# A change to a kernel

A Trainium2 kernel in Tile. Each change is traced through the code before it is run; then its result is given, and at the end why.

## The reference

~~~python
import math
import jax, jax.numpy as jnp
from jax import lax
import numpy as np
D_MODEL = 1024
BATCH = 1
SEQ = 512
DEPTH = 2
HEAD_DIM = 64
MIX_WIDTH = D_MODEL
FOURIER_WIDTH = MIX_WIDTH // 2
N_HEADS = (MIX_WIDTH - FOURIER_WIDTH) // HEAD_DIM
N_KV_HEADS = 2
KV_GROUP = N_HEADS // N_KV_HEADS
WINDOW = 128
BLOCK = 128
ROPE_THETA = 10000.0
D_FF = 2816
CONV_WIDTH = 3
EPS = 1e-6
Q_COLS = N_HEADS * HEAD_DIM
KV_COLS = N_KV_HEADS * HEAD_DIM
IN_COLS = FOURIER_WIDTH + Q_COLS + 2 * KV_COLS
kernel_name = "hybrid_fourier_swa_convffn_encoder"
def rmsnorm(x, g):
    xf = x.astype(jnp.float32)
    y = xf * lax.rsqrt(jnp.mean(xf * xf, axis=-1, keepdims=True) + EPS)
    return (y * g.astype(jnp.float32)).astype(x.dtype)
def rope(x):
    s, d = x.shape[1], x.shape[-1]
    inv_freq = 1.0 / (ROPE_THETA ** (jnp.arange(0, d, 2, dtype=jnp.float32) / d))
    ang = jnp.arange(s, dtype=jnp.float32)[:, None] * inv_freq[None, :]
    cos = jnp.cos(ang)[None, :, None, :]
    sin = jnp.sin(ang)[None, :, None, :]
    xf = x.astype(jnp.float32)
    x1, x2 = xf[..., : d // 2], xf[..., d // 2:]
    return jnp.concatenate([x1 * cos - x2 * sin, x2 * cos + x1 * sin], axis=-1).astype(x.dtype)
def fourier_mix(u, w_f, b_f):
    f = jnp.fft.fft2(u.astype(jnp.float32), axes=(1, 2), norm="ortho").real.astype(u.dtype)
    return f @ w_f + b_f
def windowed_gqa(q, k, v, sink):
    b, s, _, d = q.shape
    nb = s // BLOCK
    qb = q.reshape(b, nb, BLOCK, N_KV_HEADS, KV_GROUP, d)
    pad = ((0, 0), (BLOCK, BLOCK), (0, 0), (0, 0))
    kp, vp = jnp.pad(k, pad), jnp.pad(v, pad)
    kb = jnp.concatenate([kp[:, i * BLOCK: i * BLOCK + s].reshape(b, nb, BLOCK, N_KV_HEADS, d) for i in range(3)], axis=2)
    vb = jnp.concatenate([vp[:, i * BLOCK: i * BLOCK + s].reshape(b, nb, BLOCK, N_KV_HEADS, d) for i in range(3)], axis=2)
    scores = jnp.einsum("bnqkgd,bnjkd->bnkgqj", qb, kb).astype(jnp.float32) / math.sqrt(d)
    blk = jnp.arange(nb)[:, None]
    qpos = blk * BLOCK + jnp.arange(BLOCK)[None, :]
    kpos = blk * BLOCK - BLOCK + jnp.arange(3 * BLOCK)[None, :]
    valid = (kpos[:, None, :] >= 0) & (kpos[:, None, :] < s) & (jnp.abs(qpos[:, :, None] - kpos[:, None, :]) <= WINDOW)
    scores = jnp.where(valid[None, :, None, None], scores, jnp.finfo(jnp.float32).min)
    sink_col = jnp.broadcast_to(sink.astype(jnp.float32).reshape(1, 1, N_KV_HEADS, KV_GROUP, 1, 1), scores.shape[:-1] + (1,))
    probs = jax.nn.softmax(jnp.concatenate([scores, sink_col], axis=-1), axis=-1)[..., :-1]
    out = jnp.einsum("bnkgqj,bnjkd->bnqkgd", probs.astype(v.dtype), vb)
    return out.reshape(b, s, N_HEADS * d)
def dwconv_centred(h, w, bias):
    hp = jnp.pad(h, ((0, 0), (1, 1), (0, 0)))
    return hp[:, :-2] * w[0] + hp[:, 1:-1] * w[1] + hp[:, 2:] * w[2] + bias
def setup_inputs(seed: int = 0) -> dict:
    key = jax.random.key(seed)
    ks = jax.random.split(key, 16)
    f32 = jnp.float32
    res_scale = (2.0 * DEPTH) ** -0.5
    def nrm(k, shape, scale):
        return jax.random.normal(k, shape, f32) * scale
    return {
        "x": nrm(ks[0], (BATCH, SEQ, D_MODEL), 1.0),
        "norm1": 1.0 + nrm(ks[1], (DEPTH, D_MODEL), 0.02),
        "w_in": nrm(ks[2], (DEPTH, D_MODEL, IN_COLS), D_MODEL ** -0.5),
        "w_fourier": nrm(ks[3], (DEPTH, FOURIER_WIDTH, FOURIER_WIDTH), FOURIER_WIDTH ** -0.5),
        "b_fourier": nrm(ks[4], (DEPTH, FOURIER_WIDTH), 0.02),
        "q_norm": 1.0 + nrm(ks[5], (DEPTH, HEAD_DIM), 0.02),
        "k_norm": 1.0 + nrm(ks[6], (DEPTH, HEAD_DIM), 0.02),
        "sink": nrm(ks[7], (DEPTH, N_HEADS), 0.5),
        "g_fourier_out": 1.0 + nrm(ks[8], (DEPTH, FOURIER_WIDTH), 0.02),
        "g_attn_out": 1.0 + nrm(ks[9], (DEPTH, Q_COLS), 0.02),
        "w_o": nrm(ks[10], (DEPTH, MIX_WIDTH, D_MODEL), MIX_WIDTH ** -0.5 * res_scale),
        "norm2": 1.0 + nrm(ks[11], (DEPTH, D_MODEL), 0.02),
        "w_up": nrm(ks[12], (DEPTH, D_MODEL, 2 * D_FF), D_MODEL ** -0.5),
        "conv_w": nrm(ks[13], (DEPTH, CONV_WIDTH, 2 * D_FF), CONV_WIDTH ** -0.5),
        "conv_b": nrm(ks[14], (DEPTH, 2 * D_FF), 0.02),
        "w_down": nrm(ks[15], (DEPTH, D_FF, D_MODEL), D_FF ** -0.5 * res_scale),
    }
def reference(x, norm1, w_in, w_fourier, b_fourier, q_norm, k_norm, sink, g_fourier_out, g_attn_out, w_o, norm2, w_up, conv_w, conv_b, w_down):
    b, s, _ = x.shape
    for l in range(DEPTH):
        h = rmsnorm(x, norm1[l])
        p = h @ w_in[l]
        u = p[..., :FOURIER_WIDTH]
        q = p[..., FOURIER_WIDTH:FOURIER_WIDTH + Q_COLS].reshape(b, s, N_HEADS, HEAD_DIM)
        k = p[..., FOURIER_WIDTH + Q_COLS:FOURIER_WIDTH + Q_COLS + KV_COLS].reshape(b, s, N_KV_HEADS, HEAD_DIM)
        v = p[..., FOURIER_WIDTH + Q_COLS + KV_COLS:].reshape(b, s, N_KV_HEADS, HEAD_DIM)
        y_f = fourier_mix(u, w_fourier[l], b_fourier[l])
        q = rope(rmsnorm(q, q_norm[l]))
        k = rope(rmsnorm(k, k_norm[l]))
        y_a = windowed_gqa(q, k, v, sink[l])
        mix = jnp.concatenate([rmsnorm(y_f, g_fourier_out[l]), rmsnorm(y_a, g_attn_out[l])], axis=-1)
        x = x + mix @ w_o[l]
        h = rmsnorm(x, norm2[l])
        up = dwconv_centred(h @ w_up[l], conv_w[l], conv_b[l])
        gate, val = up[..., :D_FF], up[..., D_FF:]
        x = x + (jax.nn.silu(gate) * val) @ w_down[l]
    return x
_drawn_inputs = setup_inputs
def setup_inputs(seed=0):
    import zlib
    import numpy as np
    out = dict(_drawn_inputs(seed))
    spreads = {}
    factors = {'norm1': 3.169,
     'b_fourier': 3.3,
     'q_norm': 6.724,
     'k_norm': 7.362,
     'sink': 8.0,
     'g_fourier_out': 6.714,
     'g_attn_out': 5.834,
     'norm2': 5.515,
     'conv_b': 5.217}
    for name, (base, spread) in spreads.items():
        noise = np.random.default_rng([zlib.crc32(name.encode()), seed]).standard_normal(out[name].shape)
        drawn = base * np.exp(spread * noise) if base else spread * noise
        out[name] = __import__('jax').numpy.asarray(drawn.astype(out[name].dtype))
    for name, factor in factors.items():
        out[name] = (out[name] * factor).astype(out[name].dtype)
    return out
~~~

## The kernel

This version passes the check below.

~~~python
import math
from contextlib import nullcontext
import concourse.bass as bass
import concourse.tile as tile
from concourse import mybir
from concourse.masks import make_identity
F32 = mybir.dt.float32
F32R = mybir.dt.float32r
I32 = mybir.dt.int32
AF = mybir.ActivationFunctionType
ALU = mybir.AluOpType
AX = mybir.AxisListType
PSUM = bass.MemoryType.PSUM
P = 128
D = 1024
S = 512
L = 2
HD = 64
NH = 8
NKV = 2
KT = D // P
NB = S // P
FW = 512
NF = FW // P
DFF = 2816
FT = DFF // P
EPS = 1e-6
NEG = -1.0e30
NWARM = 10
RATE, STEP0 = 1, 12
FFN_BANKS = ("mm", "mm", "mm", "av", "sc", "sc")
GROUPS = [(0, 8), (8, 8), (16, 6)]
def encoder_kernel(tc, t):
    nc = tc.nc
    ctxs = []
    def pool(**kw):
        cm = tc.tile_pool(**kw)
        ctxs.append(cm)
        return cm.__enter__()
    cp = pool(name="const", bufs=1)
    wp = pool(name="weights", bufs=3)
    tp = pool(name="temps", bufs=2)
    sp = pool(name="small", bufs=2)
    ps = pool(name="psum", bufs=2, space=PSUM)
    dp = pool(name="scratch", bufs=1, space=bass.MemoryType.DRAM)
    uid = [0]
    nps = [0]
    def nm(s):
        uid[0] += 1
        return f"{s}_{uid[0]}"
    def f(x):
        return x.bitcast(F32)
    BANKS = {"mm": 3, "sc": 2, "tp": 2, "av": 1}
    TEMPS = {"act": (1024, 8), "m4": (1024, 5), "slab": (1024, 4), "pT": (2560, 2),
             "tA": (512, 6), "tF": (512, 6), "sq": (512, 2), "praw": (1024, 1)}
    def psum(tag="mm"):
        return ps.tile([P, 512], F32, tag=tag, name=nm("ps"), bufs=BANKS[tag])
    def temp(n, tag, dt=F32):
        size, bufs = TEMPS[tag]
        return tp.tile([P, size], dt, tag=tag, name=nm(tag), bufs=bufs)[:, :n]
    def pair(tag, n=512):
        return temp(2 * n, tag, F32R).rearrange("p (s q) -> p s q", s=2)
    def halves(z):
        return [z[:, s, :] for s in range(2)]
    def act(out, in_, func=AF.Copy, **kw):
        return nc.scalar.activation(out, in_, func, **kw)
    def tt(out, a, b, op, eng=None):
        return (eng or nc.vector).tensor_tensor(out, a, b, op=op)
    def stt(out, a, s, b, op0, op1):
        return nc.vector.scalar_tensor_tensor(out=out, in0=a, scalar=s, in1=b, op0=op0, op1=op1)
    def split(hi, lo, src, scale=None, eng=None):
        if scale is None:
            act(hi, src)
            tt(lo, src, f(hi), ALU.subtract, eng)
        else:
            act(hi, src, scale=scale)
            stt(lo, src, scale, f(hi), ALU.mult, ALU.subtract)
    def put(dst, src, scale=None):
        if len(dst) == 2:
            split(dst[0], dst[1], src, scale=scale)
        else:
            act(dst[0], src, scale=1.0 if scale is None else scale)
    def mm3(out, a, b, start, stop, after=None, **kw):
        with tc.issue_after(after) if after is not None else nullcontext():
            if len(a) == 1:
                nc.tensor.matmul(out, a[0], b[0], start=start, stop=stop, **kw)
                return
            nc.tensor.matmul(out, a[0], b[0], start=start, stop=False, **kw)
            nc.tensor.matmul(out, a[1], b[0], start=False, stop=False, **kw)
            nc.tensor.matmul(out, a[0], b[1], start=False, stop=stop, **kw)
    def wtile():
        return wp.tile([P, 1024], F32, tag="wraw", name=nm("wraw"))
    def wload(src, n, raw=None):
        raw = wtile() if raw is None else raw
        nc.sync.dma_start(raw[:, :n], src)
        return raw[:, :n]
    def wsplit(raw, eng=None, hi_eng=None):
        hi = wp.tile([P, 512], F32R, tag="whi", name=nm("whi"), bufs=5)
        lo = wp.tile([P, 512], F32R, tag="wlo", name=nm("wlo"), bufs=5)
        n = raw.shape[-1]
        if hi_eng is None:
            act(hi[:, :n], raw)
        else:
            hi_eng.tensor_copy(hi[:, :n], raw)
        tt(lo[:, :n], raw, f(hi)[:, :n], ALU.subtract, eng)
        return hi, lo
    def wchunks(src, n, step=512, eng=None):
        raw = wload(src, n)
        return [wsplit(raw[:, c:min(c + step, n)], eng) for c in range(0, n, step)]
    kept = {}
    def presplit(l):
        late = []
        def keep(key, src):
            n = src.shape[-1]
            two = [temp(n, "tA", F32R) for _ in range(2)]
            split(two[0], two[1], src)
            kept[key] = [dp.tile([P, n], F32, tag=f"{key}{s}", name=nm("kept")) for s in range(2)]
            store()
            late.append(lambda: [nc.sync.dma_start(o, f(z)) for o, z in zip(kept[key], two)])
        def store():
            while late:
                late.pop()()
        def cols(src, n, step):
            def load():
                raw = temp(1024, "praw")
                nc.sync.dma_start(raw[:, :n], src)
                return [raw[:, c:c + step] for c in range(0, n, step)]
            return load
        def prepare(kind, raw):
            if kind == "u":
                return fold_wu(raw)
            return fold_wf(raw) if kind == "f" else raw
        jobs = []
        for grp in (1, 0):
            for kk in range(KT // 2):
                jobs.append((cols(t["w_qkv"][l, grp, kk], 768, 384), [f"qkv{grp}{2 * kk + i}" for i in range(2)]))
        for kk in range(KT // 2):
            jobs.append((lambda kk=kk: load_wu(l, kk, temp(1024, "praw")), [f"u{2 * kk + i}" for i in range(2)]))
        for j in range(NF):
            jobs.append((lambda j=j: [load_wf(l, j, temp(1024, "praw"))], [f"f{j}"]))
        for half in range(2):
            for mp in range(KT // 2):
                jobs.append((cols(t["w_o"][l, half, :, mp * 1024:(mp + 1) * 1024], 1024, 512),
                             [f"o{half}{2 * mp + i}" for i in range(2)]))
        got = jobs[0][0]()
        for n, (_, keys) in enumerate(jobs):
            for i, key in enumerate(keys):
                keep(key, prepare(key[0], got[i]))
                if i == len(keys) - 1 and n + 1 < len(jobs):
                    got = jobs[n + 1][0]()
                yield
        store()
        while True:
            yield
    def fetch(key, n=512):
        w = [wp.tile([P, 512], F32R, tag=z, name=nm(z), bufs=5) for z in ("whi", "wlo")]
        for o, z in zip(w, kept[key]):
            nc.sync.dma_start(f(o)[:, :n], z)
        return w
    def rsqrt(ssq, n, inv, tag, bufs=2):
        v, r = [sp.tile([P, n], F32, tag=tag + z, name=nm(tag + z), bufs=bufs) for z in "vr"]
        nc.vector.tensor_scalar(v, ssq, inv, EPS, op0=ALU.mult, op1=ALU.add)
        if n <= NB:
            nc.gpsimd.tensor_tensor(r, v, mhalf[:, :1].to_broadcast([P, n]), op=ALU.pow)
            return r
        q = sp.tile([P, n], F32, tag=tag + "q", name=nm(tag + "q"), bufs=bufs)
        it = sp.tile([P, n], I32, tag=tag + "i", name=nm(tag + "i"), bufs=bufs)
        nc.vector.tensor_scalar(it, v.bitcast(I32), 1, None, op0=ALU.logical_shift_right)
        nc.vector.tensor_scalar(r.bitcast(I32), it, -1, float(0x5F3759DF), op0=ALU.mult, op1=ALU.add)
        for _ in range(3):
            tt(q, r, r, ALU.mult)
            stt(q, q, -0.5, v, ALU.mult, ALU.mult)
            stt(r, q, 1.5, r, ALU.add, ALU.mult)
        return r
    def col_rstd(acc, inv, tag="tp"):
        pt = psum(tag)
        for b in range(NB):
            nc.tensor.matmul(pt[:, 2 * b:2 * b + 2], acc[:, b * P:(b + 1) * P], ones2, start=True, stop=True)
        return rsqrt(pt[:, 0:2 * NB:2], NB, inv, "n")
    def row_rstd(r, tag="tp"):
        pt = psum(tag)
        for b in range(NB):
            nc.tensor.matmul(pt[:, b * P:(b + 1) * P], r[:, b:b + 1].to_broadcast([P, P]), ident, start=True, stop=True)
        rb = cp.tile([P, 512], F32, tag="rb", name=nm("rb"), bufs=2)
        act(rb, pt)
        return rb
    pa = cp.tile([P, 72], F32, tag="pa", name="pa")
    nc.sync.dma_start(pa, t["pa"])
    x = [cp.tile([P, 512], F32, tag=f"x{k}", name=f"x{k}") for k in range(KT)]
    first_w = []
    for k in range(KT):
        nc.sync.dma_start(x[k], t["xT"][k])
        if k % 2 == 0 and k < 6:
            first_w.append(wload(t["w_qkv"][0, 1, k // 2], 768))
    pb = cp.tile([P, 1248], F32, tag="pb", name="pb")
    nc.sync.dma_start(pb, t["pb"])
    pos = [0]
    def cut(src, *shape):
        n = math.prod(shape)
        v = src[:, pos[0]:pos[0] + n]
        pos[0] += n
        d = " ".join("abc"[:len(shape)])
        return v.rearrange(f"p ({d}) -> p {d}", **dict(zip("abc", shape)))
    g1, g2 = cut(pa, L, KT), cut(pa, L, KT)
    gF, gA, bF = cut(pa, L, NF), cut(pa, L, NF), cut(pa, L, NF)
    sink = cut(pa, L, NH)
    pos[0] = 0
    cw, cb = cut(pb, L, 3, 2 * FT), cut(pb, L, 2 * FT)
    qkg = cut(pb, L, 4, HD)
    mask = cut(pb, 3 * P)
    zero = temp(512, "sq")
    nc.vector.memset(zero, 0.0)
    warm = temp(512, "sq", F32R)
    act(warm, zero)
    wps = psum("sc")
    for _ in range(NWARM):
        nc.tensor.matmul(wps, warm[:, :P], warm, start=True, stop=True)
    ident = cp.tile([P, P], F32, tag="ident", name="ident")
    make_identity(nc, ident)
    ones2 = cp.tile([P, 2], F32, tag="ones2", name="ones2")
    nc.vector.memset(ones2, 1.0)
    mhalf = cp.tile([P, 1], F32, tag="mhalf", name="mhalf")
    nc.vector.memset(mhalf, -0.5)
    nsink = cp.tile([P, L, NH], F32, tag="nsink", name="nsink")
    nc.vector.tensor_scalar(nsink, sink, -1.0, None, op0=ALU.mult)
    def load_tables(l):
        rows = t["dft"].rearrange("i p c -> (i p) c")[:, 257:]
        tab = []
        for i in range(2):
            raw = temp(512, "m4") if l else cp.tile([P, 512], F32, tag=f"th{i}", name=nm("tab"))
            nc.sync.dma_start(raw[:, :257], t["dft"][i, :, :257])
            if i == 0:
                nc.vector.memset(raw[:1, 257:512], 0.0)
                nc.sync.dma_start(raw[1:16, 257:512], rows[:15])
                nc.sync.dma_start(raw[16:, 257:512], rows[15:P - 1])
            else:
                nc.sync.dma_start(raw[:, 257:512], rows[P - 1:2 * P - 1])
            if l:
                tab.append([cp.tile([P, 512], F32R, tag=f"t{z}{i}", name=nm("tab")) for z in "hl"])
                split(*tab[i], raw)
            else:
                tab.append([raw])
        raw = temp(258, "m4") if l else cp.tile([P, 258], F32, tag="altr", name=nm("altr"))
        nc.vector.memset(raw, 0.0)
        nc.sync.dma_start(raw[:1], t["alt"])
        alt = raw
        if l:
            alt = cp.tile([P, 258], F32R, tag="altr", name=nm("altr"))
            act(alt, raw)
        raw = temp(512, "m4") if l else cp.tile([P, 512], F32, tag="wt0", name=nm("wt"))
        nc.vector.memset(raw, 0.0)
        nc.sync.dma_start(raw[:1], t["w_fourier"][l, 256:257, :])
        wt = [raw]
        if l:
            wt = [cp.tile([P, 512], F32R, tag=f"wt{z}", name=nm("wt")) for z in range(2)]
            split(*wt, raw)
        return tab, alt, wt
    def add_square(acc, src, first, tag="sq"):
        if first:
            act(acc, src, AF.Square)
        else:
            sq = temp(512, tag)
            act(sq, src, AF.Square)
            tt(acc, acc, sq, ALU.add)
    def norm_tile(k, g, acc):
        a = pair("act")
        split(a[:, 0, :], a[:, 1, :], x[k], scale=g[:, k:k + 1])
        add_square(acc, x[k], k == 0)
        return a
    def accum(tag="acc"):
        return cp.tile([P, 512], F32, tag=tag, name=nm(tag), bufs=1)
    def fold(dst, src):
        nc.vector.tensor_copy(dst[..., 0:257:256], src[..., 0:257:256])
        tt(dst[..., 1:256], src[..., 1:256], src[..., 511:256:-1], ALU.add)
        tt(dst[..., 257:512], src[..., 1:256], src[..., 511:256:-1], ALU.subtract)
    def fold_wu(raw, w=None):
        w = temp(512, "tA") if w is None else w
        fold(w, raw)
        return w
    def wwhole():
        return wp.tile([P, 512], F32, tag="whi", name=nm("whi"), bufs=5)
    def load_wf(l, j, raw=None):
        raw = wtile() if raw is None else raw
        nc.sync.dma_start(raw[:, :512].rearrange("p (z c) -> p z c", z=2),
                          t["w_fold"][l, j].rearrange("p (z c) -> p z c", z=2)[:, :, :256])
        return raw
    def fold_wf(raw, w=None):
        w = temp(512, "tA") if w is None else w
        tt(w[:, :256], raw[:, :256], raw[:, 256:512], ALU.add)
        tt(w[:, 256:], raw[:, :256], raw[:, 256:512], ALU.subtract)
        nc.vector.memset(w[:1, 256:384], 0.0)
        return w
    def load_wu(l, kk, raw=None):
        raw = wtile() if raw is None else raw
        nc.sync.dma_start(raw.rearrange("p (k c) -> p k c", k=2),
                          t["w_in"][l, 2 * kk * P:2 * (kk + 1) * P, 0:FW].rearrange("(k p) c -> p k c", p=P))
        return [raw[:, k * 512:(k + 1) * 512] for k in range(2)]
    LANDED = {3: (0, 0), 4: (1, 1), 5: (0, 1), 6: (1, 0)}
    def pieces(kp):
        for tag, n in (("slab", 2), ("pT", 5), ("m4", 2)):
            for _ in range(TEMPS[tag][1]):
                whole = temp(512 * n, tag, F32R)
                yield from [whole[:, i * 512:(i + 1) * 512] for i in range(n)]
    def seven_gu(b1, b2, room):
        t13, t24 = temp(512, "tF"), temp(512, "tF")
        lo, hi = slice(0, 256), slice(256, 512)
        tt(t13[:, lo], b1[:, hi], b1[:, lo], ALU.subtract)
        tt(t13[:, hi], b2[:, hi], b1[:, hi], ALU.subtract)
        tt(t24[:, lo], t13[:, lo], b2[:, hi], ALU.subtract)
        tt(t24[:, hi], t24[:, lo], b2[:, lo], ALU.add)
        g = {}
        one = next(room)
        g["B11"] = [one[:, lo], one[:, hi]]
        split(*g["B11"], b1[:, lo])
        for src, keys in ((b2, ("B21", "B22")), (t13, ("T1", "T3")), (t24, ("T2", "T4"))):
            two = [next(room), next(room)]
            split(*two, src)
            for key, cols in zip(keys, (lo, hi)):
                g[key] = [z[:, cols] for z in two]
        return g
    def seven_w(l, m, f0, kp):
        n = kp * P
        a, b = [wload(t["w_down"][l, m + i, :, f0 * P:f0 * P + 2 * n], 2 * n) for i in range(2)]
        a11, a12, a21, a22 = a[:, :n], a[:, n:], b[:, :n], b[:, n:]
        yield "X", wsplit(a11), "B11", 0, 0
        s1 = temp(n, "tF")
        tt(s1, a21, a22, ALU.add)
        yield "Y", wsplit(s1), "T1", 1, 1
        s2 = temp(n, "tF")
        tt(s2, a11, s1, ALU.subtract)
        yield "X", wsplit(s2), "T2", 0, 1
        yield "Z", wsplit(a12), "B21", 0, 0
        s3 = temp(n, "tF")
        tt(s3, a11, a21, ALU.subtract)
        yield "X", wsplit(s3), "T3", 1, 1
        s4 = temp(n, "tF")
        tt(s4, a12, s2, ALU.add)
        yield "Y", wsplit(s4), "B22", 0, 1
        yield "X", wsplit(a22), "T4", 1, 0
    acc = accum()
    xg = [norm_tile(k, g1[:, 0, :], acc) for k in range(KT)]
    for l in range(L):
        r1 = col_rstd(acc, 1.0 / D)
        vp = cp.tile([P, NB, P], F32, tag="v", name=nm("v"))
        qraw = {}
        for grp in (1, 0):
            pq = [psum("mm" if b < 3 else "av") for b in range(NB)]
            for kk in range(KT // 2):
                if not l:
                    raw = first_w.pop(0) if first_w else wload(t["w_qkv"][l, grp, kk], 768)
                for k in (2 * kk, 2 * kk + 1):
                    if l:
                        w = fetch(f"qkv{grp}{k}", 384)
                    else:
                        w = wsplit(raw[:, (k % 2) * 384:(k % 2 + 1) * 384], hi_eng=nc.vector if grp == 1 else None)
                    for b in range(NB):
                        mm3(pq[b][:, :384], [xg[k][:, s, b * P:(b + 1) * P] for s in range(2)],
                            [w[s][:, :384] for s in range(2)], k == 0, k == KT - 1)
            if grp:
                rb1 = row_rstd(r1)
            z = temp(1536, "pT").rearrange("p (b c) -> p b c", b=NB)
            n = 256 if grp else 384
            for b in range(NB):
                act(z[:, b, :n], pq[b][:, :n], scale=r1[:, b:b + 1])
                if grp:
                    act(vp[:, b, :], pq[b][:, 256:384], scale=r1[:, b:b + 1])
            for i in range(n // P):
                qraw[(3 if i == 0 else "k") if grp else i] = z[:, :, i * P:(i + 1) * P].rearrange("p b (h d) -> p b h d", h=2)
        hs = {}
        def fold_h(k):
            hr = temp(512, "tF")
            stt(hr, x[k], g1[:, l, k:k + 1], rb1, ALU.mult, ALU.mult)
            if l:
                hf = temp(512, "tF")
                fold(hf, hr)
                hs[k] = halves(pair("slab"))
                split(*hs[k], hf)
                return
            if k % 2 == 0:
                two = temp(1024, "slab")
                hs[k], hs[k + 1] = [two[:, :512]], [two[:, 512:]]
            fold(hs[k][0], hr)
        for k in range(4):
            fold_h(k)
        ra = sp.tile([P, 4, NB, HD], F32, tag="ropetab", name=nm("ropetab"), bufs=1)
        nc.sync.dma_start(ra, t["rope"])
        for i in range(4):
            tt(ra[:, i], ra[:, i], qkg[:, l, i, None, :].to_broadcast([P, NB, HD]), ALU.mult)
        ropeA, ropeB = (ra[:, 0], ra[:, 2]), (ra[:, 1], ra[:, 3])
        dims = dict(b=NB, h=2)
        shape = [P, NB, 2, HD]
        qs_scale = {}
        def prep(us):
            n = len(us)
            ssq = sp.tile([P, n, NB, 2], F32, tag=f"qkssq{n}", name=nm("qkssq"), bufs=1)
            t12 = []
            for i, u in enumerate(us):
                two = temp(1024, "act").rearrange("p (z b h d) -> p z b h d", z=2, **dims)
                act(two[:, 1], qraw[u], AF.Square)
                nc.vector.tensor_reduce(out=ssq[:, i], in_=two[:, 1], axis=AX.X, op=ALU.add)
                t12.append(two)
            r = rsqrt(ssq.rearrange("p n b h -> p (n b h)"), n * NB * 2, 1.0 / HD, f"qk{n}", 1)
            r = r.rearrange("p (n b h) -> p n b h", n=n, h=2)
            nr = sp.tile([P, n, NB, 2], F32, tag=f"qknr{n}", name=nm("qknr"), bufs=1)
            nc.vector.tensor_scalar(nr, r, -1.0 / math.sqrt(HD), None, op0=ALU.mult)
            out = []
            for i, u in enumerate(us):
                t1, t2 = t12[i][:, 0], t12[i][:, 1]
                isk = u == "k"
                src = qraw[u]
                if isk:
                    src = t1
                    tt(t1, qraw[u], r[:, i, :, :, None].to_broadcast(shape), ALU.mult)
                else:
                    qs_scale[u] = nr[:, i]
                for z in range(2):
                    d0, d1 = z * 32, 32 - z * 32
                    tt(t2[:, :, :, d0:d0 + 32], src[:, :, :, d1:d1 + 32],
                       ropeB[isk][:, :, None, d0:d0 + 32].to_broadcast([P, NB, 2, 32]), ALU.mult)
                tt(t1, src, ropeA[isk][:, :, None, :].to_broadcast(shape), ALU.mult)
                tt(t1, t1, t2, ALU.add)
                if isk:
                    kss = []
                    for h in range(2):
                        ks = temp(1024, "m4", F32R).rearrange("p (b s c d) -> p b s c d", b=NB, s=2, c=2)
                        split(ks[:, :, 0], ks[:, :, 1], t1[:, :, h, None, :].to_broadcast([P, NB, 2, HD]))
                        kss.append(ks)
                    out.append(kss)
                    continue
                qs = temp(1024, "m4", F32R).rearrange("p (b h s d) -> p b h s d", s=2, **dims)
                split(qs[:, :, :, 0, :], qs[:, :, :, 1, :], t1)
                out.append(qs)
            return out
        def turn_q(qs, tag):
            o = pair(tag)
            for h in range(2):
                pt = psum("tp")
                for b in range(NB):
                    nc.tensor.transpose(pt[:, b * P:(b + 1) * P], f(qs[:, b, h].rearrange("p s d -> p (s d)")), ident)
                act(o[:, h, :], pt)
            return o
        def turn_k(kss):
            o = [pair("m4") for _ in range(NKV)]
            for h in range(2):
                for s in range(2):
                    pt = psum("tp")
                    for b in range(NB):
                        nc.tensor.transpose(pt[:, b * P:(b + 1) * P],
                                            f(kss[h][:, b, s].rearrange("p c d -> p (c d)")), ident)
                    act(o[h][:, s, :], pt)
            return o
        accA = accum()
        steps = []
        ya = {}
        both_ready = mybir.DependencyInfo(mybir.DependencyClass.Sync, mybir.DependencyReason.DATA)
        def attention(p, first_pair):
            g = p // 2
            py = psum("av")
            stats = [[sp.tile([P, NB], F32, tag=f"{z}{e}", name=nm(z)) for z in ("nmax", "den")] for e in range(2)]
            pT = temp(2560, "pT").rearrange("p (z e b q) -> p z e b q", z=2, e=2, q=P)
            for half in range(2):
                for i in (2 * half, 2 * half + 1):
                    j0, j1 = max(0, i - 1), min(NB - 1, i + 1)
                    n = (j1 - j0 + 1) * P
                    m0 = P if i == 0 else 0
                    b0 = (0, 2, 0, 3)[i]
                    for e in range(2):
                        h = 2 * p + e
                        nmax, den = stats[e]
                        sc = psum("sc")
                        for s in range(2):
                            nc.tensor.matmul(sc[:, :n], qT[p][:, e, i * P:(i + 1) * P], kT[g][:, s, j0 * P:(j1 + 1) * P],
                                             start=s == 0, stop=s == 1)
                        pr = temp(385, "tA")
                        nc.gpsimd.tensor_copy(pr[:, n:n + 1], nsink[:, l, h:h + 1])
                        nc.vector.tensor_tensor_reduce(
                            out=pr[:, :n], in0=sc[:, :n], in1=mask[:, m0:m0 + n], scale=qs_scale[p][:, i, e:e + 1],
                            scalar=nsink[:, l, h:h + 1], op0=ALU.add, op1=ALU.min, accum_out=nmax[:, i:i + 1])
                        act(pr[:, :n + 1], pr[:, :n + 1], AF.Exp, scale=-1.0, bias=nmax[:, i:i + 1], accum_out=den[:, i:i + 1])
                        nc.vector.reciprocal(den[:, i:i + 1], den[:, i:i + 1])
                        nc.gpsimd.tensor_scalar(pr[:, :n], pr[:, :n], den[:, i:i + 1], 1.0, op0=ALU.mult, op1=ALU.mult)
                        pp = psum("tp")
                        for j in range(n // P):
                            tr = nc.tensor.transpose(pp[:, j * P:(j + 1) * P], pr[:, j * P:(j + 1) * P], ident)
                        steps.append(tr.ins)
                        ready = act(pT[:, half, e, b0:b0 + n // P, :].rearrange("p b q -> p (b q)"), pp[:, :n])
                for j in ((0, 1, 2), (1, 2, 3))[half]:
                    i0, i1 = max(2 * half, j - 1), min(2 * half + 1, j + 1)
                    b0 = (0, 2, 0, 3)[i0] + j - max(0, i0 - 1)
                    for e in range(2):
                        pv = nc.tensor.matmul(py[64 * e:64 * e + 64, i0 * P:(i1 + 1) * P], vp[:, j, 64 * g:64 * g + 64],
                                         pT[:, half, e, b0:b0 + 2 * (i1 - i0) + 1:2, :], start=(half, j) == (0, 0),
                                         stop=(half, j) == (1, 3), skip_group_check=True)
                        tc.add_manual_dep(pv.ins, ready.ins.name, both_ready, reason="paired values")
            ya[p] = pair("act")
            split(ya[p][:, 0, :], ya[p][:, 1, :], py, scale=gA[:, l, p:p + 1])
            add_square(accA, py, first_pair)
        if l == 0:
            tabs, alts, wt = load_tables(l)
        kss, qs3 = prep(("k", 3))
        kT = turn_k(kss)
        qT = {3: turn_q(qs3, "m4")}
        pee = [psum(), psum(), psum("av")]
        poo = psum()
        for kk in range(KT // 2):
            if not l:
                wu = load_wu(l, kk)
            for k in (2 * kk, 2 * kk + 1):
                if k >= 4:
                    fold_h(k)
                w = fetch(f"u{k}") if l else [fold_wu(wu[k % 2], wwhole())]
                h = hs[k]
                st, sp_ = k == 0, k == KT - 1
                we = [z[:, 0:258] for z in w]
                wo = [z[:, 256:512] for z in w]
                for m in range(3):
                    mm3(pee[m][:, :258], [z[:, m * P:(m + 1) * P] for z in h], we, st, sp_)
                for m in range(2):
                    mm3(poo[:, m * 256:(m + 1) * 256], [z[:, 256 + m * P:384 + m * P] for z in h], wo,
                        st and m == 0, sp_, skip_group_check=True)
        def tail_out(pe, scale, turned):
            b = halves(tp.tile([P, 2, 258], F32R if l else F32, tag="tail", name=nm("tail"), bufs=2))[:1 + l]
            if turned:
                put([z[:, 1:257] for z in b], pe[2][:, :256], scale)
                put([z[:, :1] for z in b], pe[2][:, 256:257], scale)
            else:
                put(b, pe[2][:, :258], scale)
            return b
        def stage_out(pe, po, scale, turned=False):
            tiles = []
            if not l:
                two = temp(1024, "slab")
            for m in range(2):
                a = halves(pair("slab")) if l else [two[:, m * 512:(m + 1) * 512]]
                put([z[:, :257] for z in a], pe[m][:, :257], scale)
                put([z[:, 257:] for z in a], po[:, m * 256 + 1:(m + 1) * 256], scale)
                tiles.append(a)
            return tiles, tail_out(pe, scale, turned)
        ue, ut = stage_out(pee, poo, 1.0, True)
        for stage in range(2):
            pe = [psum(), psum(), psum("sc")]
            po = psum()
            for m in range(3):
                o = pe[m][:, :258]
                for i in range(2):
                    a, b = (ue, tabs) if stage == 0 else (tabs, ue)
                    mm3(o, [z[:, m * P:(m + 1) * P] for z in a[i]], [z[:, 0:258] for z in b[i]], i == 0, False)
                for z in ut:
                    if stage == 0:
                        c0 = (1, 1 + P, 0)[m]
                        nc.tensor.matmul(o, z[:, c0:c0 + P], alts, start=False, stop=z is ut[-1])
                    else:
                        nc.tensor.matmul(o, alts[:, :P], z, start=False, stop=z is ut[-1])
            for m in range(2):
                for i in range(2):
                    a, b = (ue, tabs) if stage == 0 else (tabs, ue)
                    mm3(po[:, m * 256:(m + 1) * 256], [z[:, 256 + m * P:384 + m * P] for z in a[i]],
                        [z[:, 256:512] for z in b[i]], m == 0 and i == 0, i == 1, skip_group_check=True)
            ue, ut = stage_out(pe, po, 1.0 if stage == 0 else 1.0 / 512.0)
            if stage == 0:
                for p, qs in enumerate(prep((0, 1, 2))):
                    qT[p] = turn_q(qs, "act")
                attention(3, True)
        attention(0, False)
        accF = accum("accF")
        yf = []
        for j in range(NF):
            pu = psum()
            pv = psum()
            c0, c1 = j * P, (j + 1) * P
            w = fetch(f"f{j}") if l else [fold_wf(load_wf(l, j), wwhole())]
            wsum = [[z[:, i * P:(i + 1) * P] for z in w] for i in range(4)]
            for i in range(2):
                mm3(pu[:, :258], wsum[i], [z[:, 0:258] for z in ue[i]], i == 0, False)
            mm3(pu[:, :258], [z[:, c0:c1] for z in wt], ut, False, True)
            for i in range(2):
                mm3(pv[:, :256], wsum[2 + i], [z[:, 256:512] for z in ue[i]], i == 0, i == 1)
            u = temp(258, "tF")
            act(u, pu[:, :258], AF.Identity, bias=bF[:, l, j:j + 1])
            y = temp(512, "tF")
            nc.vector.tensor_copy(y[:, 0:257:256], u[:, 0:257:256])
            tt(y[:, 1:256], u[:, 1:256], pv[:, 1:256], ALU.subtract)
            tt(y[:, 511:256:-1], u[:, 1:256], pv[:, 1:256], ALU.add)
            add_square(accF, y, j == 0, tag="tF")
            yf.append(y)
        rbF = row_rstd(col_rstd(accF, 1.0 / FW, "mm"), "mm")
        ys = []
        for j in range(NF):
            stt(yf[j], yf[j], gF[:, l, j:j + 1], rbF, ALU.mult, ALU.mult)
            a = pair("slab")
            split(a[:, 0, :], a[:, 1, :], yf[j])
            ys.append(a)
        for p in (1, 2):
            attention(p, False)
        nfill = [0]
        def proj(order, src, w, tag):
            o = psum(tag)
            for i, k in enumerate(order):
                after = None
                if src is ys:
                    after = steps[min(STEP0 + nfill[0] // RATE, 31)]
                    nfill[0] += 1
                mm3(o, [z[:, k * P:(k + 1) * P] for z in w], [src[k][:, s, :] for s in range(2)], i == 0, i == NF - 1, after)
            return o
        def wo(half, mp):
            if l:
                return [fetch(f"o{half}{2 * mp + i}") for i in range(2)]
            return wchunks(t["w_o"][l, half, :, mp * 1024:(mp + 1) * 1024], 1024)
        for mp in range(KT // 2):
            for i, w in enumerate(wo(0, mp)):
                m = 2 * mp + i
                tt(x[m], x[m], proj((0, 1, 2, 3), ys, w, "mm"), ALU.add)
        rbA = row_rstd(col_rstd(accA, 1.0 / FW))
        acc2 = accum()
        h2 = []
        for mp in range(KT // 2):
            for i, w in enumerate(wo(1, mp)):
                m = 2 * mp + i
                o = proj((3, 0, 1, 2), ya, w, ("mm", "mm", "mm", "av", "sc", "sc", "mm", "mm")[m])
                ts = temp(512, "tF")
                tt(ts, o, rbA, ALU.mult)
                tt(x[m], x[m], ts, ALU.add)
                h2.append(norm_tile(m, g2[:, l, :], acc2))
        rb2 = row_rstd(col_rstd(acc2, 1.0 / D))
        acc = accum()
        if l == 0:
            tabs, alts, wt = load_tables(1)
        ahead = presplit(l + 1) if l < L - 1 else iter(lambda: 0, 1)
        for f0, nf in GROUPS:
            kp = nf // 2
            room = pieces(kp)
            gu = []
            for n in range(nf):
                fi = f0 + n // 2 + kp * (n % 2)
                ys_ = []
                for z in range(2):
                    m = fi + z * FT
                    w = wchunks(t["w_up"][l, m], 1024)
                    nps[0] += 1
                    o = psum(FFN_BANKS[nps[0] % len(FFN_BANKS)])
                    for k in range(KT):
                        mm3(o, [q[:, (k % 4) * P:(k % 4 + 1) * P] for q in w[k // 4]], [h2[k][:, s, :] for s in range(2)],
                            k == 0, k == KT - 1)
                    u = temp(512, "tF")
                    tt(u, o, rb2, ALU.mult)
                    y = temp(512, "tF")
                    act(y, u, AF.Identity, scale=cw[:, l, 1, m:m + 1], bias=cb[:, l, m:m + 1])
                    stt(y[:, 1:], u[:, :-1], cw[:, l, 0, m:m + 1], y[:, 1:], ALU.mult, ALU.add)
                    stt(y[:, :-1], u[:, 1:], cw[:, l, 2, m:m + 1], y[:, :-1], ALU.mult, ALU.add)
                    ys_.append(y)
                    if (2 * n + z) % 3 == 2:
                        next(ahead)
                act(ys_[0], ys_[0], AF.Silu)
                tt(ys_[0], ys_[0], ys_[1], ALU.mult)
                if n % 2 == 0:
                    upper = ys_[0]
                else:
                    gu.append(seven_gu(upper, ys_[0], room))
            nxt = []
            for mp in range(KT // 2):
                for _ in range(4):
                    next(ahead)
                xy, zz = [psum(FFN_BANKS[(nps[0] + i) % len(FFN_BANKS)]) for i in (1, 2)]
                nps[0] += 2
                bank = dict(X=xy[:, :256], Y=xy[:, 256:], Z=zz[:, :256])
                for i, (b, w, g, r, c) in enumerate(seven_w(l, 2 * mp, f0, kp)):
                    m, q0 = 2 * mp + r, 256 * c
                    for k in range(kp):
                        mm3(bank[b], [z[:, k * P:(k + 1) * P] for z in w], gu[k][g], k == 0 and i in (0, 3), k == kp - 1,
                            skip_group_check=True)
                    tt(x[m][:, q0:q0 + 256], x[m][:, q0:q0 + 256], bank[b], ALU.add)
                    if l == L - 1 and f0 + nf == FT and i in LANDED:
                        m, q0 = 2 * mp + LANDED[i][0], 256 * LANDED[i][1]
                        nc.sync.dma_start(t["out"][m, :, q0:q0 + 256], x[m][:, q0:q0 + 256])
                if l < L - 1 and f0 + nf == FT:
                    nxt += [norm_tile(m, g1[:, l + 1, :], acc) for m in (2 * mp, 2 * mp + 1)]
        xg = nxt
    for cm in reversed(ctxs):
        cm.__exit__(None, None, None)
def _layout(inp):
    import numpy as np
    f32 = np.float32
    a = {k: np.asarray(v) for k, v in inp.items()}
    o = {}
    o["xT"] = a["x"][0].T.reshape(KT, P, S)
    def cols(v, n):
        return v.reshape(L, n, P).transpose(2, 0, 1)
    qn, kn = a["q_norm"], a["k_norm"]
    sw = lambda v: np.concatenate([v[:, HD // 2:], v[:, :HD // 2]], axis=1)
    inv_freq = 1.0 / (10000.0 ** (np.arange(0, HD, 2, dtype=f32) / f32(HD)))
    ang = np.arange(S, dtype=f32)[:, None] * inv_freq.astype(f32)[None, :]
    c, s = np.cos(ang), np.sin(ang)
    blk = lambda v: v.reshape(NB, P, HD).transpose(1, 0, 2)
    q, k = np.arange(P)[:, None], np.arange(P)[None, :]
    def pack(*vs):
        return np.concatenate([v.reshape(P, -1) for v in vs], axis=1)
    o["pa"] = pack(
        cols(a["norm1"], KT), cols(a["norm2"], KT), cols(a["g_fourier_out"], NF), cols(a["g_attn_out"], NF),
        cols(a["b_fourier"], NF), np.broadcast_to(a["sink"][None], (P, L, NH)))
    o["pb"] = pack(
        a["conv_w"].reshape(L, 3, 2 * FT, P).transpose(3, 0, 1, 2), cols(a["conv_b"], 2 * FT),
        np.broadcast_to(np.stack([qn, sw(qn), kn, sw(kn)], axis=1)[None], (P, L, 4, HD)),
        np.concatenate([np.where(k >= q, 0.0, NEG), np.zeros((P, P)), np.where(k <= q, 0.0, NEG)], axis=1))
    o["rope"] = np.stack([blk(np.concatenate(z, axis=1)) for z in ((c, c), (-s, s), (c, c), (-s, s))], axis=1)
    o["w_in"] = a["w_in"]
    o["w_fourier"] = a["w_fourier"]
    wf = a["w_fourier"]
    fold = np.zeros((L, 4, P, 2, FW), f32)
    for i in range(2):
        fold[:, i, :, 0] = wf[:, i * P:(i + 1) * P]
        r = FW - (i * P + np.arange(P))
        ok = r < FW
        fold[:, i, ok, 1] = wf[:, r[ok]]
        r = 1 + i * P + np.arange(P)
        ok = r < FW // 2
        fold[:, 2 + i, ok, 0] = wf[:, r[ok]]
        fold[:, 2 + i, ok, 1] = wf[:, FW - r[ok]]
    o["w_fold"] = fold.reshape(L, 4, P, 2, NF, P).transpose(0, 4, 2, 3, 1, 5).reshape(L, NF, P, 2 * FW)
    o["w_o"] = a["w_o"].reshape(L, 2, NF, P, KT, P).transpose(0, 1, 3, 4, 2, 5).reshape(L, 2, P, KT * NF * P)
    wq = a["w_in"][:, :, FW:].reshape(L, KT // 2, 2, P, 2, 384)
    o["w_qkv"] = wq.transpose(0, 4, 1, 3, 2, 5).reshape(L, 2, KT // 2, P, 768)
    o["w_up"] = a["w_up"].reshape(L, KT, P, 2 * FT, P).transpose(0, 3, 2, 1, 4).reshape(L, 2 * FT, P, KT * P)
    o["w_down"] = a["w_down"].reshape(L, FT, P, KT, P).transpose(0, 3, 2, 1, 4).reshape(L, KT, P, FT * P)
    dft = np.zeros((2, P, 512))
    r = np.arange(256)[:, None]
    dft[:, :, 0:257] = np.cos(2 * np.pi * ((r * np.arange(257)) % 512) / 512).reshape(2, P, 257)
    dft[:, :, 257:512] = np.sin(2 * np.pi * (((r + 1) * np.arange(1, 256)) % 512) / 512).reshape(2, P, 255)
    o["dft"] = dft
    o["alt"] = np.where(np.arange(258) % 2 == 0, 1.0, -1.0)[None]
    return {k: np.ascontiguousarray(v, dtype=f32) for k, v in o.items()}
def kernel(**inputs):
    import numpy as _np
    import concourse.bacc as _bacc
    from concourse.bass_utils import run_bass_kernel_spmd as _run
    nc = _bacc.Bacc("TRN2", target_bir_lowering=False, num_devices=1)
    arrays, t = {}, {}
    for name, a in _layout(inputs).items():
        arrays[f"in_{name}_dram"] = a
        t[name] = nc.dram_tensor(f"in_{name}_dram", a.shape, _mybir_dt(a), kind="ExternalInput").ap()
    t["out"] = nc.dram_tensor("out_0_dram", (KT, P, S), F32, kind="ExternalOutput").ap()
    with tile.TileContext(nc, schedule_with_timeline_sim=True) as tc:
        encoder_kernel(tc, t)
    r = _run(nc, [arrays], core_ids=[0])
    out = _np.asarray(r.results[0]["out_0_dram"])
    return _np.ascontiguousarray(out.reshape(D, S).T).reshape(1, S, D)
def _mybir_dt(a):
    return mybir.dt.from_np(a.dtype)
~~~

## The check

Each version is built for the chip and then run in the instruction-level simulator with its race detector on. The run must end, and the outputs must be finite and agree with the reference within bounds. A version can fail by a data race, a semaphore race, a deadlock, NaN or inf, wrong values, a read of memory that it has not written, or a refusal by the build. The simulator fills memory that was never written with NaN and refuses most reads of bytes that still belong to an earlier tile. Tile gives a tile its slot at its first write; tiles of one tag take their slots in the order in which the code first writes them, while other ready work may be reordered; a deadlock over slots is found when the kernel is built.

## Change 1, to the kernel above

~~~diff
--- before.py
+++ after.py
@@ -52,7 +52,7 @@
         return x.bitcast(F32)
     BANKS = {"mm": 3, "sc": 2, "tp": 2, "av": 1}
     TEMPS = {"act": (1024, 8), "m4": (1024, 5), "slab": (1024, 4), "pT": (2560, 2),
-             "tA": (512, 6), "tF": (512, 6), "sq": (512, 2), "praw": (1024, 1)}
+             "tA": (512, 6), "tF": (512, 6), "sq": (512, 2), "praw": (512, 2)}
     def psum(tag="mm"):
         return ps.tile([P, 512], F32, tag=tag, name=nm("ps"), bufs=BANKS[tag])
     def temp(n, tag, dt=F32):
@@ -120,35 +120,29 @@
         def store():
             while late:
                 late.pop()()
-        def cols(src, n, step):
-            def load():
-                raw = temp(1024, "praw")
-                nc.sync.dma_start(raw[:, :n], src)
-                return [raw[:, c:c + step] for c in range(0, n, step)]
-            return load
-        def prepare(kind, raw):
-            if kind == "u":
-                return fold_wu(raw)
-            return fold_wf(raw) if kind == "f" else raw
+        def load(src):
+            raw = temp(512, "praw")[:, :src.shape[-1]]
+            nc.sync.dma_start(raw, src)
+            return raw
         jobs = []
         for grp in (1, 0):
-            for kk in range(KT // 2):
-                jobs.append((cols(t["w_qkv"][l, grp, kk], 768, 384), [f"qkv{grp}{2 * kk + i}" for i in range(2)]))
-        for kk in range(KT // 2):
-            jobs.append((lambda kk=kk: load_wu(l, kk, temp(1024, "praw")), [f"u{2 * kk + i}" for i in range(2)]))
+            for k in range(KT):
+                c = (k % 2) * 384
+                jobs.append((f"qkv{grp}{k}", lambda g=grp, k=k, c=c: load(t["w_qkv"][l, g, k // 2, :, c:c + 384])))
+        for k in range(KT):
+            jobs.append((f"u{k}", lambda k=k: load(t["w_in"][l, k * P:(k + 1) * P, 0:FW])))
         for j in range(NF):
-            jobs.append((lambda j=j: [load_wf(l, j, temp(1024, "praw"))], [f"f{j}"]))
+            jobs.append((f"f{j}", lambda j=j: load_wf(l, j, temp(512, "praw"))))
         for half in range(2):
-            for mp in range(KT // 2):
-                jobs.append((cols(t["w_o"][l, half, :, mp * 1024:(mp + 1) * 1024], 1024, 512),
-                             [f"o{half}{2 * mp + i}" for i in range(2)]))
-        got = jobs[0][0]()
-        for n, (_, keys) in enumerate(jobs):
-            for i, key in enumerate(keys):
-                keep(key, prepare(key[0], got[i]))
-                if i == len(keys) - 1 and n + 1 < len(jobs):
-                    got = jobs[n + 1][0]()
-                yield
+            for m in range(KT):
+                jobs.append((f"o{half}{m}", lambda h=half, m=m: load(t["w_o"][l, h, :, m * 512:(m + 1) * 512])))
+        got = jobs[0][1]()
+        for n, (key, _) in enumerate(jobs):
+            raw = got
+            if n + 1 < len(jobs):
+                got = jobs[n + 1][1]()
+            keep(key, fold_wu(raw) if key[0] == "u" else fold_wf(raw) if key[0] == "f" else raw)
+            yield
         store()
         while True:
             yield
@@ -648,8 +642,7 @@
                     stt(y[:, 1:], u[:, :-1], cw[:, l, 0, m:m + 1], y[:, 1:], ALU.mult, ALU.add)
                     stt(y[:, :-1], u[:, 1:], cw[:, l, 2, m:m + 1], y[:, :-1], ALU.mult, ALU.add)
                     ys_.append(y)
-                    if (2 * n + z) % 3 == 2:
-                        next(ahead)
+                    next(ahead)
                 act(ys_[0], ys_[0], AF.Silu)
                 tt(ys_[0], ys_[0], ys_[1], ALU.mult)
                 if n % 2 == 0:
@@ -658,8 +651,6 @@
                     gu.append(seven_gu(upper, ys_[0], room))
             nxt = []
             for mp in range(KT // 2):
-                for _ in range(4):
-                    next(ahead)
                 xy, zz = [psum(FFN_BANKS[(nps[0] + i) % len(FFN_BANKS)]) for i in (1, 2)]
                 nps[0] += 2
                 bank = dict(X=xy[:, :256], Y=xy[:, 256:], Z=zz[:, :256])
~~~

### Trace

1. The diff, hunk by hunk.
 - `TEMPS["praw"]` goes from `(1024, 1)` to `(512, 2)`: one SBUF tag in pool `temps`.
 - In `presplit`, `cols` and `prepare` go and `load(src)` comes, with one `praw` tile per key. `jobs` now holds one `(key, loader)` pair per key, and the generator loads job n+1 before it keeps job n and yields once per job. It touches tags `praw` and `tA`, and the DRAM tiles `kept[key]`.
 - In the FFN loop, `if (2 * n + z) % 3 == 2: next(ahead)` becomes an unconditional `next(ahead)`.
 - In the down-projection loop, `for _ in range(4): next(ahead)` is deleted.
 No semaphore is written by hand. PSUM tags and banks are untouched.

2. Space. Before, `praw` took 1024 × 4 × 1 = 4096 bytes per partition; now it takes 512 × 4 × 2 = 4096 bytes. There is no growth, so it closes at once.

3. Shapes of the new loads.
 - qkv: `t["w_qkv"][l, g, k // 2, :, c:c + 384]` is [128, 384], and `temp(512, "praw")[:, :384]` matches. For k=5, kk=2 and c=384, the second half of that 768-wide row, where the old `raw[:, 384:768]` came from.
 - u: `t["w_in"][l, k * P:(k + 1) * P, 0:FW]` is [128, 512]. The old `load_wu` put rows (2kk+i)·128 onward into half i, which are the same rows.
 - f: `load_wf(l, j, temp(512, "praw"))` writes `raw[:, :512]`, and `fold_wf` reads columns 0:256 and 256:512. It fits in 512.
 - o: `m * 512:(m + 1) * 512` with m=7 gives 3584:4096, and the width is KT·NF·P = 4096. The old mp=3, i=1 piece was 3584:4096 too.
 The lambdas bind `g`, `k`, `c`, `j`, `h`, `m` as default arguments, so no late binding picks a last value. All addresses agree.

4. Do the two `praw` slots suffice when the load runs ahead?
 - First next: `got` is job 0 in slot 0. Then `raw = got`, and job 1 is loaded into slot 1 before `keep` of job 0 reads slot 0.
 - Second next: job 2 needs slot 0, whose readers (`split` for qkv10) are already traced. Job 1 is live in slot 1.
 - Middle trip, n=16 (`u0`): job 17 takes the slot of job 15, already kept; `fold_wu(raw)` then reads job 16.
 - Last trip, n=43: `n + 1 < len(jobs)` is false, so nothing is loaded.
 At most two tiles are live, and each new tile waits only on readers earlier in the code. No slot cycle arises here.

5. Do the `tA` slots suffice? In `keep`, `two` is allocated and split, then `store()` emits the previous key's writes, then the new writes go into `late`. With a fold the live tiles are the fold result (1), the new pair (2) and the pending pair (2): five against six bufs. The pending pair is released by `store()` in the same call. This closes on `store()` standing in `keep` before the next allocation.

6. Are the engines and operands legal? The new DMAs are issued by `nc.sync.dma_start`, plain F32 to F32 from DRAM to SBUF, with contiguous last dims. There is no cast or accumulate, which the Trainium skill's page "DMA: Bandwidth & Descriptors" ties to the GpSimd queue. Legal.

7. How many jobs are there? qkv gives 2 × 8 = 16, u gives 8, f gives 4, o gives 2 × 8 = 16: 44 jobs, so 44 yields inside the loop. The closing `store()` stands after the loop, so it runs only on the 45th `next`.

8. How many calls of `next(ahead)` reach this generator? `ahead = presplit(l + 1) if l < L - 1 else iter(lambda: 0, 1)` creates it at l=0 only; at l=1 the name is rebound to a dummy iterator.
 - Before: the `% 3 == 2` condition fires 5, 5 and 4 times for nf = 8, 8, 6 (16, 16 and 12 trips), 14 in all. The mp loop added 3 × 4 × 4 = 48. The total of 62 exceeds 45.
 - After: 2 × (8 + 8 + 6) = 44. The mp loop adds none.
 So exactly 44 calls arrive, one short of the 45 that step 7 requires.

9. What does the missing call leave undone? Trace of the tail:
 - 43rd next (job 42, `o16`): splits `o16`, `store()` writes `o15`, and `late` holds `o16`.
 - 44th next (job 43, `o17`): splits `o17`, creates `kept["o17"]`, `store()` writes `o16`, `late` holds the lambda for `o17`, then `yield`.
 - No 45th next comes. The final `store()` after the loop never runs. Dropping the generator when `ahead` is rebound closes it at the `yield` and does not run the lines after the loop; there is no `finally`.
 The two `nc.sync.dma_start(o, f(z))` for `o17` are never emitted.

10. Could another line write `kept["o17"]`? The only writes to `kept` tiles are in that lambda. Each DRAM tile has its own tag, `o170` and `o171`, in `dp` with `bufs=1`, and no other key's bytes lie there. Nothing writes them.

11. Is the tile read? At l=1, `wo(1, 3)` returns `[fetch(f"o1{2 * 3 + i}") for i in range(2)]`, that is `fetch("o16")` and `fetch("o17")`. `kept["o17"]` exists as a Python entry, so there is no KeyError. `nc.sync.dma_start(f(o)[:, :n], z)` then reads both DRAM tiles into `whi` and `wlo`, and `proj` uses them for x[7]. This is a read of two tiles without any write, on every schedule.

12. Do the other keys have their stores before their fetches? `qkv10` is stored at the 2nd next and fetched at the start of l=1; `o16` is stored at the 44th. All are traced before layer 1, and Tile tracks the dependence through the tile. Only `o17` is missing.

13. Weighing. Shapes, space and slots all close. One fault stands: 44 `next` calls against the 45 that flush `late`, so `kept["o17"]` is read in layer 1 unwritten. It is certain. Since a slot comes with the first write, this tile never gets one, so the refusal may fall at the build or at the read. If the read went through, NaN-filled scratch would reach x[7]. The first thing met is the unwritten read itself, so the forecast is a read of never-written memory, with a build-side or NaN report less likely.

Verdict before the run: it reads memory that it has not written, or goes out of bounds (chance of passing: 2 in 100).

### Result

The version produced NaN or inf.

~~~text
NonfiniteError: kept_1238_5485 has 65536 nan elements, 100%
~~~

## Trying a fix

Steps 9, 11 and 13 found this: `kept["o17"]` is fetched unwritten. The 65536 NaN elements are 128 × 512, one whole kept tile, likely `o170` or `o171`. The last key's flush must happen inside the 44th `next`, keeping one job per matmul group.

~~~diff
--- before.py
+++ after.py
@@ -143,6 +143,7 @@
                 got = jobs[n + 1][1]()
             keep(key, fold_wu(raw) if key[0] == "u" else fold_wf(raw) if key[0] == "f" else raw)
+            if n + 1 == len(jobs):
+                store()
             yield
-        store()
         while True:
             yield
~~~

The 44th `next` now emits both DMAs for `o17` before it yields, so all 44 keys are written before layer 1. No tile and no byte is added. For their data the stores wait only on the split just traced, so no slot cycle follows on the sync queue. What remains is that the part of layer 1 after the NaN read was never run; the addresses checked in step 3 make a hidden wrong value unlikely. Chance of passing: 94 in 100.

The patched version passed the check.

The pass confirms the patch as a cure: both stores of the last key now exist and stay tracked through their tiles. It gives up no part of the change; only the last two stores no longer trail by a call. "must happen inside the 44th `next`" is too strong: one further `next(ahead)`, after the 44th and before layer 1 begins, would reach the old closing `store()` as well. That the part of layer 1 after the NaN read "was never run" is not shown: the message does not say where the run stopped. The patched version was not run on a chip.

## Why change 1 failed

The rule comes from the generator's code: work deferred past the last yield needs one more call than there are jobs, unless the last job flushes it itself. Before the change, 62 calls against a need of 45 protected these lines. By the code a chip is harmed too: `x[7]` would take whatever bytes the scratch held (not run).

The trace in hindsight. The trace reached the right cause, but it named the unwritten read as the report and the result was NaN. Steps 7 to 11 decided it. Step 13 is false twice. From "this tile never gets one" (a slot) no refusal at the build follows: the tile was placed and its elements were reported. "a build-side or NaN report less likely" fails: the NaN report came. Both rested on a guess about how a DRAM tile without a writer is treated. The result settles that the build accepts such a tile and that the simulator reports its contents as NaN; the message does not say whether the read went on. The pass of the patched version bears out the missing flush as the only fault that the check met.

To carry over. When a change alters how often a generator is advanced, count its calls against its yields plus any flush that stands after the last yield. Then find the reader of the last deferred item.
